# A change to a kernel

A Trainium2 kernel in Tile. Each change is traced through the code before it is run; then its result is given, and at the end why.

## The inputs

From the reference program:

~~~python
D_MODEL = 1024
BATCH = 1
SEQ = 2048
DEPTH = 1
CHUNK = 64
D_MIX = D_MODEL
HEAD_DIM = 64
N_HEADS_A = 8
N_HEADS_B = 8
D_A = N_HEADS_A * HEAD_DIM
D_B = N_HEADS_B * HEAD_DIM
SG_BLOCK = 128
Q_BLOCK = 128
D_FF = 2816
CONV_W = 3
EPS = 1e-6
D_IN = 2 * D_A + 3 * D_B + N_HEADS_B
kernel_name = "hymba_gmlp_fox_convffn"
_drawn_inputs = setup_inputs
def setup_inputs(seed: int = 0) -> dict:
    key = jax.random.key(seed)
    ks = jax.random.split(key, 14)
    L = DEPTH
    nrm = jax.random.normal
    return {
        "x": nrm(ks[0], (BATCH, SEQ, D_MODEL), jnp.float32),
        "norm_mix_g": 1.0 + 0.02 * nrm(ks[1], (L, D_MODEL), jnp.float32),
        "w_in": nrm(ks[2], (L, D_MODEL, D_IN), jnp.float32) * D_MODEL ** -0.5,
        "f_bias": 3.0 + 0.5 * nrm(ks[3], (L, N_HEADS_B), jnp.float32),
        "sg_ln_g": 1.0 + 0.02 * nrm(ks[4], (L, N_HEADS_A, HEAD_DIM), jnp.float32),
        "sg_w": nrm(ks[5], (L, N_HEADS_A, SG_BLOCK, SG_BLOCK), jnp.float32) * SG_BLOCK ** -0.5,
        "sg_b": 1.0 + 0.1 * nrm(ks[6], (L, N_HEADS_A, SG_BLOCK), jnp.float32),
        "w_out": nrm(ks[7], (L, D_MIX, D_MODEL), jnp.float32) * D_MIX ** -0.5,
        "norm_ffn_g": 1.0 + 0.02 * nrm(ks[8], (L, D_MODEL), jnp.float32),
        "w_up": nrm(ks[9], (L, D_MODEL, 2 * D_FF), jnp.float32) * D_MODEL ** -0.5,
        "w_conv": nrm(ks[10], (L, CONV_W, 2 * D_FF), jnp.float32) * CONV_W ** -0.5,
        "b_conv": 0.02 * nrm(ks[11], (L, 2 * D_FF), jnp.float32),
        "w_down": nrm(ks[12], (L, D_FF, D_MODEL), jnp.float32) * D_FF ** -0.5,
        "norm_final_g": 1.0 + 0.02 * nrm(ks[13], (D_MODEL,), jnp.float32),
    }
def setup_inputs(seed=0):
    import zlib
    import numpy as np
    out = dict(_drawn_inputs(seed))
    spreads = {}
    factors = {'norm_mix_g': 3.347,
     'sg_ln_g': 7.966,
     'norm_ffn_g': 12.255,
     'b_conv': 24.799,
     'norm_final_g': 20.645,
     'sg_b': 2.865}
    for name, (base, spread) in spreads.items():
        noise = np.random.default_rng([zlib.crc32(name.encode()), seed]).standard_normal(out[name].shape)
        drawn = base * np.exp(spread * noise) if base else spread * noise
        out[name] = __import__('jax').numpy.asarray(drawn.astype(out[name].dtype))
    for name, factor in factors.items():
        out[name] = (out[name] * factor).astype(out[name].dtype)
    return out
~~~

## The kernel

This version passes the check below.

~~~python
from contextlib import ExitStack
import concourse.bass as bass
import concourse.tile as tile
from concourse import mybir
from concourse.masks import make_identity
from concourse._compat import with_exitstack
F32 = mybir.dt.float32
F32R = mybir.dt.float32r
BF16 = mybir.dt.bfloat16
AF = mybir.ActivationFunctionType
ALU = mybir.AluOpType
AX = mybir.AxisListType
PSUM = bass.MemoryType.PSUM
DRAM = bass.MemoryType.DRAM
P = 128
S = 2048
D = 1024
KC = D // P
DFF = 2816
NF = DFF // P
HALF = 1024
TB = 512
EPS = 1e-6
BIG = 1e30
DEPTH = {"tp": 2, "raw": 2}
def f32(ap):
    return ap.bitcast(F32)
class Block:
    def __init__(self, ctx, tc, a):
        self.ctx, self.tc, self.nc, self.a = ctx, tc, tc.nc, a
        self.uid = 0
        self.bufs = {}
        self.depth = dict(DEPTH)
    def nm(self, s):
        self.uid += 1
        return f"{s}_{self.uid}"
    def til(self, pool, shape, dt, tag, bufs=None):
        n = self.bufs.setdefault((pool, tag), bufs or self.depth.get(tag))
        kw = {} if n is None else {"bufs": n}
        return pool.tile(shape, dt, tag=tag, name=self.nm(tag), **kw)
    def bufs_for(self, **kw):
        self.depth.update(kw)
    def cast_pool(self, out, in_):
        self.nc.gpsimd.tensor_scalar(out, in_, 1.0, 0.0, ALU.mult, ALU.add)
    def load_unit(self, src, inner, eng=None):
        nc = self.nc
        raw = self.til(self.wpool, [P, 1024], F32, "raw")
        hi = self.til(self.wpool, [P, 1024], F32R, "whi")
        lo = self.til(self.wpool, [P, 1024], F32R, "wlo")
        v = lambda t: t.rearrange("p (a b) -> p a b", b=inner)
        nc.sync.dma_start(v(raw), src)
        self.cast_pool(hi, raw)
        (eng or nc.vector).tensor_tensor(lo, raw, f32(hi), op=ALU.subtract)
        return v(hi), v(lo)
    def rms_scale(self, pool, src, junk):
        nc = self.nc
        ss = self.til(pool, [P, 1], F32, "ss")
        nc.scalar.activation(junk, src, AF.Square, accum_out=ss)
        rs = self.til(pool, [P, 1], F32, "rs")
        nc.vector.tensor_scalar(rs, ss, 1.0 / D, EPS, ALU.mult, ALU.add)
        r = self.til(pool, [P, 1], F32, "rstd")
        nc.gpsimd.tensor_tensor(r, rs, self.mhalf[:, 0:1], op=ALU.pow)
        return r
    def transpose_split(self, pp, tag, rows, c, g, hi, lo):
        nc = self.nc
        ps = self.til(pp, [P, TB], F32, tag)
        for i in range(4):
            nc.tensor.transpose(ps[:, i * P:(i + 1) * P], rows[i][:, c * P:(c + 1) * P], self.ident)
        if g is None:
            nc.scalar.activation(hi, ps, AF.Copy)
            nc.vector.tensor_tensor(lo, ps, f32(hi), op=ALU.subtract)
        else:
            nc.scalar.activation(hi, ps, AF.Copy, scale=g)
            nc.vector.scalar_tensor_tensor(lo, ps, g, f32(hi), op0=ALU.mult, op1=ALU.subtract)
    def mm3(self, ps, ah, al, bh, bl, first=True, last=True):
        n = len(ah)
        mm = self.nc.tensor.matmul
        for k in range(n):
            mm(ps, lhsT=ah[k], rhs=bh[k], start=first and k == 0, stop=False)
            mm(ps, lhsT=ah[k], rhs=bl[k], start=False, stop=False)
            mm(ps, lhsT=al[k], rhs=bh[k], start=False, stop=last and k == n - 1)
    def constants(self):
        nc, a = self.nc, self.a
        cp = self.cpool = self.ctx.enter_context(self.tc.tile_pool(name="const", bufs=1))
        self.ident = cp.tile([P, P], F32, name="ident")
        make_identity(nc, self.ident)
        self.mhalf = cp.tile([P, 64], F32, name="mhalf")
        nc.gpsimd.memset(self.mhalf, -0.5)
        self.colA = cp.tile([P, 112], F32, name="colA")
        self.colB = cp.tile([P, 96], F32, name="colB")
        self.halo = cp.tile([P, 2 * NF, 2], F32, name="halo")
        nc.gpsimd.memset(self.halo, 0.0)
        with self.tc.tile_pool(name="cst", bufs=1) as st, self.tc.tile_pool(name="cps", bufs=1, space=PSUM) as pp:
            r0 = st.tile([112, P], F32, name="r0")
            r1 = st.tile([96, P], F32, name="r1")
            cv = a["w_conv"][0].rearrange("w (c p) -> w c p", p=P)
            nc.sync.dma_start(r0[0:8, :], a["norm_mix_g"][0].rearrange("(c p) -> c p", p=P))
            nc.sync.dma_start(r0[8:16, :], a["norm_ffn_g"][0].rearrange("(c p) -> c p", p=P))
            nc.sync.dma_start(r0[16:24, :], a["sg_b"][0])
            nc.sync.dma_start(r0[24:68, :], cv[0])
            nc.sync.dma_start(r0[68:112, :], cv[1])
            nc.sync.dma_start(r1[0:44, :], cv[2])
            nc.sync.dma_start(r1[44:88, :], a["b_conv"][0].rearrange("(c p) -> c p", p=P))
            nc.sync.dma_start(r1[88:96, :], a["sg_b"][0])
            p0 = pp.tile([P, 112], F32, name="p0")
            p1 = pp.tile([P, 96], F32, name="p1")
            nc.tensor.transpose(p0, r0, self.ident[:112, :112])
            nc.tensor.transpose(p1, r1, self.ident[:96, :96])
            nc.vector.tensor_copy(self.colA, p0)
            nc.vector.tensor_copy(self.colB, p1)
        self.g_mix = self.colA[:, 0:8]
        self.g_ffn = self.colA[:, 8:16]
        self.sgb = self.colA[:, 16:24]
        self.cw0 = self.colA[:, 24:68]
        self.cw1 = self.colA[:, 68:112]
        self.cw2 = self.colB[:, 0:44]
        self.cb = self.colB[:, 44:88]
    def scratch(self):
        dp = self.ctx.enter_context(self.tc.tile_pool(name="dram", bufs=1, space=DRAM))
        t = lambda n, s: [dp.tile(s, F32, name=f"{n}{i}") for i in range(2)]
        self.qh = t("qh", [8, 64, HALF])
        self.ql = t("ql", [8, 64, HALF])
        self.kh = t("kh", [8, 64, HALF])
        self.kl = t("kl", [8, 64, HALF])
        self.cn = t("cn", [8, 2, HALF])
        self.cc = t("cc", [8, 2, HALF])
        self.vd = t("vd", [HALF, 8, P])
        self.mixh = [dp.tile([D, TB], F32, name=f"mixh{i}") for i in range(4)]
        self.mixl = [dp.tile([D, TB], F32, name=f"mixl{i}") for i in range(4)]
        self.x1 = [dp.tile([TB, D], F32, name=f"x1_{i}") for i in range(4)]
    def phase_a(self):
        tc = self.tc
        with ExitStack() as es:
            self.tpool = es.enter_context(tc.tile_pool(name="hT", bufs=2))
            sp = es.enter_context(tc.tile_pool(name="apool", bufs=2))
            kp = es.enter_context(tc.tile_pool(name="aconst", bufs=1))
            pp = es.enter_context(tc.tile_pool(name="aps", bufs=1, space=PSUM))
            self.a_consts(kp, sp, pp)
            hT = [self.a_norm(0, b, sp, pp) for b in range(2)]
            for half in range(2):
                hT = self.a_half(half, hT, sp, kp, pp)
    def a_consts(self, kp, sp, pp):
        nc, a = self.nc, self.a
        w_in = a["w_in"][0].rearrange("(c p) n -> p c n", p=P)
        self.w_in = w_in
        wfr = kp.tile([P, 8, 8], F32, name="wfr")
        nc.sync.dma_start(wfr, w_in[:, :, 2560:2568])
        self.wf = kp.tile([P, 8, 16], F32R, name="wf")
        nc.vector.tensor_copy(self.wf[:, :, 0:8], wfr)
        nc.vector.tensor_tensor(self.wf[:, :, 8:16], wfr, f32(self.wf[:, :, 0:8]), op=ALU.subtract)
        self.fb = kp.tile([P, 8], F32, name="fb")
        nc.sync.dma_start(self.fb, a["f_bias"].broadcast_to([P, 8]))
        self.lng = kp.tile([P, 512], F32, name="lng")
        nc.sync.dma_start(self.lng, a["sg_ln_g"].rearrange("l h d -> l (h d)").broadcast_to([P, 512]))
        self.tri = kp.tile([P, 896], F32R, name="tri")
        tf = self.til(sp, [P, 1024], F32, "x", 4)[:, 0:896]
        nc.gpsimd.memset(tf, 1.0)
        nc.gpsimd.affine_select(out=tf, in_=tf, compare_op=ALU.is_ge, fill=0.0, base=-384,
                                pattern=[[1, 896]], channel_multiplier=-1)
        nc.vector.tensor_copy(self.tri, tf)
        self.carry = kp.tile([8, 1], F32, name="carry")
        nc.gpsimd.memset(self.carry, 0.0)
        sw = self.til(sp, [P, 1024], F32, "x", 4)
        nc.sync.dma_start(sw.rearrange("t (h s) -> t h s", h=8), a["sg_w"][0].rearrange("h t s -> t h s"))
        nc.gpsimd.memset(sw.rearrange("t (h s) -> t h s", h=8)[0:64, :, 64:128], 0.0)
        self.swh = kp.tile([P, 8, P], F32R, name="swh")
        self.swl = kp.tile([P, 8, P], F32R, name="swl")
        for q in range(2):
            ps = self.til(pp, [P, TB], F32, "tp", 2)
            for i in range(4):
                h = q * 4 + i
                nc.tensor.transpose(ps[:, i * P:(i + 1) * P], sw[:, h * P:(h + 1) * P], self.ident)
            hi = self.swh[:, 4 * q:4 * q + 4, :].rearrange("p a b -> p (a b)")
            lo = self.swl[:, 4 * q:4 * q + 4, :].rearrange("p a b -> p (a b)")
            nc.scalar.activation(hi, ps, AF.Copy)
            nc.vector.tensor_tensor(lo, ps, f32(hi), op=ALU.subtract)
    def a_norm(self, half, blk, sp, pp):
        nc = self.nc
        xs = []
        for i in range(4):
            t0 = half * HALF + blk * TB + i * P
            x = self.til(sp, [P, D], F32, "x", 4)
            nc.sync.dma_start(x, self.a["x"][0, t0:t0 + P, :])
            junk = self.til(sp, [P, D], BF16, "ln", 4)
            r = self.rms_scale(sp, x, junk)
            nc.gpsimd.tensor_scalar(x, x, r, 0.0, ALU.mult, ALU.add)
            xs.append(x)
        hi = self.til(self.tpool, [P, KC, TB], F32R, "thi", 2)
        lo = self.til(self.tpool, [P, KC, TB], F32R, "tlo", 2)
        for c in range(KC):
            self.transpose_split(pp, "tp", xs, c, self.g_mix[:, c:c + 1], hi[:, c, :], lo[:, c, :])
        return hi, lo
    def a_half(self, half, hT, sp, kp, pp):
        nc = self.nc
        ch = lambda t, sl: [t[:, k, sl] for k in range(KC)]
        for b in range(2):
            self.a_forget(half, b, hT[b], sp, pp)
        for kind, col in (("k", 1536), ("q", 1024)):
            for c in range(4):
                wh, wl = self.load_unit(self.w_in[:, :, col + c * P:col + (c + 1) * P], P)
                for b in range(2):
                    ps = self.til(pp, [P, TB], F32, "mm", 4)
                    self.mm3(ps, ch(wh, slice(0, P)), ch(wl, slice(0, P)),
                             ch(hT[b][0], slice(0, TB)), ch(hT[b][1], slice(0, TB)))
                    hi = self.til(sp, [P, TB], F32R, "st", 6)
                    lo = self.til(sp, [P, TB], F32R, "st", 6)
                    sc = -0.125 if kind == "q" else 1.0
                    nc.scalar.activation(hi, ps, AF.Copy, scale=sc)
                    nc.vector.scalar_tensor_tensor(lo, ps, sc, f32(hi), op0=ALU.mult, op1=ALU.subtract)
                    dh, dl = (self.qh, self.ql) if kind == "q" else (self.kh, self.kl)
                    tsl = slice(b * TB, (b + 1) * TB)
                    nc.sync.dma_start(dh[half][2 * c:2 * c + 2, :, tsl].rearrange("h d t -> (h d) t"), f32(hi))
                    nc.sync.dma_start(dl[half][2 * c:2 * c + 2, :, tsl].rearrange("h d t -> (h d) t"), f32(lo))
        def token_major(col):
            us = [self.load_unit(self.w_in[:, 2 * j:2 * j + 2, col:col + 512], 512) for j in range(4)]
            wh = [us[k // 2][0][:, k % 2, :] for k in range(KC)]
            wl = [us[k // 2][1][:, k % 2, :] for k in range(KC)]
            for t in range(8):
                ps = self.til(pp, [P, TB], F32, "mm", 4)
                tsl = slice((t % 4) * P, (t % 4 + 1) * P)
                self.mm3(ps, ch(hT[t // 4][0], tsl), ch(hT[t // 4][1], tsl), wh, wl)
                yield t, ps
        for t, ps in token_major(2048):
            v = self.til(sp, [P, 8, P], F32R, "vst", 1)
            pv = ps.rearrange("p (h d) -> p h d", h=8)
            nc.scalar.activation(v[:, :, 0:64], pv, AF.Copy)
            nc.vector.tensor_tensor(v[:, :, 64:128], pv, f32(v[:, :, 0:64]), op=ALU.subtract)
            nc.sync.dma_start(self.vd[half][t * P:(t + 1) * P], f32(v))
        u = self.til(kp, [P, 8, TB], F32, "u", 1)
        for t, ps in token_major(0):
            nc.scalar.activation(u[:, t, :], ps, AF.Gelu)
        vh = vl = None
        nxt = []
        for t, ps in token_major(512):
            if t % 4 == 0:
                vh = self.til(kp, [P, 4, TB], F32R, "vnh", 1)
                vl = self.til(kp, [P, 4, TB], F32R, "vnl", 1)
            self.a_layernorm(ps, vh[:, t % 4, :], vl[:, t % 4, :], sp)
            if t % 4 == 3:
                if half == 0:
                    nxt.append(self.a_norm(1, t // 4, sp, pp))
                self.a_gate(u[:, t - 3:t + 1, :], vh, vl, pp)
                self.a_mix(half * 2 + t // 4, u[:, t - 3:t + 1, :], sp, pp)
        return nxt
    def a_mix(self, blk, u, sp, pp):
        for c in range(4):
            hi = self.til(sp, [P, TB], F32R, "st", 6)
            lo = self.til(sp, [P, TB], F32R, "st", 6)
            self.transpose_split(pp, "tp", [u[:, i, :] for i in range(4)], c, None, hi, lo)
            cs = slice(c * P, (c + 1) * P)
            self.nc.sync.dma_start(self.mixh[blk][cs, :], f32(hi))
            self.nc.sync.dma_start(self.mixl[blk][cs, :], f32(lo))
    def a_gate(self, u, vh, vl, pp):
        nc = self.nc
        for h in range(8):
            ps = self.til(pp, [P, 4, 64], F32, "gt", 2)
            hs = slice(h * 64, (h + 1) * 64)
            nc.tensor.matmul(ps, lhsT=self.swh[:, h, :], rhs=vh[:, :, hs], start=True, stop=False)
            nc.tensor.matmul(ps, lhsT=self.swh[:, h, :], rhs=vl[:, :, hs], start=False, stop=False)
            nc.tensor.matmul(ps, lhsT=self.swl[:, h, :], rhs=vh[:, :, hs], start=False, stop=True)
            nc.vector.scalar_tensor_tensor(u[:, :, hs], ps, self.sgb[:, h:h + 1], u[:, :, hs],
                                           op0=ALU.add, op1=ALU.mult)
    def a_layernorm(self, ps, vh, vl, sp):
        nc = self.nc
        h3 = lambda t: t.rearrange("p (h d) -> p h d", h=8)
        v = self.til(sp, [P, TB], F32, "ln", 4)
        nc.scalar.activation(v, ps, AF.Gelu)
        st = self.til(sp, [P, 8], F32, "lns", 6)
        nc.vector.tensor_reduce(st, h3(v), axis=AX.X, op=ALU.add)
        mu = self.til(sp, [P, 8], F32, "lns", 6)
        nc.vector.tensor_scalar(mu, st, 1.0 / 64, None, ALU.mult)
        bc = lambda t: t.unsqueeze(2).broadcast_to([P, 8, 64])
        nc.vector.tensor_tensor(h3(v), h3(v), bc(mu), op=ALU.subtract)
        sq = self.til(sp, [P, TB], F32, "ln", 4)
        nc.scalar.activation(sq, v, AF.Square)
        s2 = self.til(sp, [P, 8], F32, "lns", 6)
        nc.vector.tensor_reduce(s2, h3(sq), axis=AX.X, op=ALU.add)
        nc.vector.tensor_scalar(s2, s2, 1.0 / 64, EPS, ALU.mult, ALU.add)
        r = self.til(sp, [P, 8], F32, "lns", 6)
        nc.gpsimd.tensor_tensor(r, s2, self.mhalf[:, 0:8], op=ALU.pow)
        nc.vector.tensor_tensor(h3(v), h3(v), bc(r), op=ALU.mult)
        nc.gpsimd.tensor_tensor(v, v, self.lng, op=ALU.mult)
        self.cast_pool(vh, v)
        nc.vector.tensor_tensor(vl, v, f32(vh), op=ALU.subtract)
    def a_forget(self, half, b, hT, sp, pp):
        nc = self.nc
        pl = self.til(pp, [16, TB], F32, "gt", 2)
        for k in range(KC):
            nc.tensor.matmul(pl, lhsT=self.wf[:, k, :], rhs=hT[0][:, k, :], start=k == 0, stop=False)
            nc.tensor.matmul(pl, lhsT=self.wf[:, k, :], rhs=hT[1][:, k, :], start=False, stop=k == KC - 1)
        lg = self.til(sp, [16, TB], F32, "ln", 4)
        nc.scalar.activation(lg, pl, AF.Copy)
        pt = self.til(pp, [P, 4, 16], F32, "gt", 2)
        for i in range(4):
            nc.tensor.transpose(pt[:, i, :], lg[:, i * P:(i + 1) * P], self.ident[:16, :16])
        t = lambda: self.til(sp, [P, 4, 8], F32, "fs", 12)
        z0, z = t(), t()
        nc.vector.tensor_copy(z0, pt[:, :, 8:16])
        nc.vector.tensor_tensor(z, pt[:, :, 0:8], z0, op=ALU.add)
        nc.vector.tensor_tensor(z, z, self.fb.unsqueeze(1).broadcast_to([P, 4, 8]), op=ALU.add)
        az, e, u, d, ru, lu = t(), t(), t(), t(), t(), t()
        nc.scalar.activation(az, z, AF.Abs)
        nc.scalar.activation(e, az, AF.Exp, scale=-1.0)
        nc.vector.tensor_scalar(u, e, 1.0, None, ALU.add)
        nc.vector.scalar_tensor_tensor(d, u, -1.0, e, op0=ALU.add, op1=ALU.subtract)
        nc.vector.reciprocal(ru, u)
        nc.vector.tensor_tensor(d, d, ru, op=ALU.mult)
        nc.scalar.activation(lu, u, AF.Ln)
        nc.vector.tensor_tensor(lu, lu, d, op=ALU.subtract)
        nc.vector.scalar_tensor_tensor(lu, z, 0.0, lu, op0=ALU.min, op1=ALU.subtract)
        lh = self.til(sp, [P, 4, 8], F32R, "fr", 4)
        ll = self.til(sp, [P, 4, 8], F32R, "fr", 4)
        nc.vector.tensor_copy(lh, lu)
        nc.vector.tensor_tensor(ll, lu, f32(lh), op=ALU.subtract)
        pc = self.til(pp, [8, TB], F32, "gt", 2)
        for i in range(4):
            w = self.tri[:, 384 - P * i:384 - P * i + TB]
            nc.tensor.matmul(pc, lhsT=lh[:, i, :], rhs=w, start=i == 0, stop=False)
            nc.tensor.matmul(pc, lhsT=ll[:, i, :], rhs=w, start=False, stop=i == 3)
        c = self.til(sp, [8, TB], F32, "ln", 4)
        nc.vector.tensor_scalar(c, pc, self.carry, None, ALU.add)
        nc.vector.tensor_copy(self.carry, c[:, TB - 1:TB])
        tsl = slice(b * TB, (b + 1) * TB)
        for sc, dst in ((1.0, self.cc), (-1.0, self.cn)):
            rh = self.til(sp, [8, TB], F32R, "st", 6)
            rl = self.til(sp, [8, TB], F32R, "st", 6)
            nc.scalar.activation(rh, c, AF.Copy, scale=sc)
            nc.vector.scalar_tensor_tensor(rl, c, sc, f32(rh), op0=ALU.mult, op1=ALU.subtract)
            nc.sync.dma_start(dst[half][:, 0, tsl], f32(rh))
            nc.sync.dma_start(dst[half][:, 1, tsl], f32(rl))
    def phase_bc(self):
        tc = self.tc
        with ExitStack() as es:
            cp = es.enter_context(tc.tile_pool(name="cpool", bufs=1))
            pp = es.enter_context(tc.tile_pool(name="bcps", bufs=1, space=PSUM))
            with ExitStack() as eb:
                bp = eb.enter_context(tc.tile_pool(name="bpool", bufs=1))
                kp = eb.enter_context(tc.tile_pool(name="bconst", bufs=1))
                self.b_consts(kp)
                for _ in self.b_half(0, bp, pp):
                    pass
                fill = self.c_half(0, cp, pp)
                for _ in self.b_half(1, bp, pp):
                    next(fill, None)
                for _ in fill:
                    pass
            for _ in self.c_half(1, cp, pp):
                pass
    def b_consts(self, kp):
        nc = self.nc
        self.nrow = 10
        self.bufs_for(s=3, t=2, o=1, mm=2)
        mask = self.mask = kp.tile([P, TB], F32, name="mask")
        nc.gpsimd.memset(mask, 0.0)
        nc.gpsimd.affine_select(out=mask, in_=mask, compare_op=ALU.is_ge, fill=BIG, base=384,
                                pattern=[[-1, TB]], channel_multiplier=1)
        self.M1 = [kp.tile([P, TB], F32R, name=f"m1_{j}") for j in range(6)]
        self.T1 = [kp.tile([P, TB], F32R, name=f"t1_{i}") for i in range(2)]
        self.nm1 = self.nt1 = 0
        for m in self.M1:
            nc.gpsimd.memset(f32(m[64:128, :]), 0.0)
            nc.sync.dma_start(f32(m[66:68, :]), self.ones_d)
        for t in self.T1:
            nc.gpsimd.memset(f32(t[64:128, :]), 0.0)
            nc.gpsimd.memset(f32(t[64:66, :]), 1.0)
    def b_half(self, half, bp, pp):
        nc = self.nc
        for h in range(8):
            M1, M2, V = [], [], []
            for j in range(2 * half + 2):
                hf, sl = j // 2, slice((j % 2) * TB, (j % 2 + 1) * TB)
                m1 = self.M1[self.nm1 % 6]
                self.nm1 += 1
                nc.sync.dma_start(f32(m1[0:64, :]), self.kh[hf][h, :, sl])
                nc.sync.dma_start(f32(m1[64:66, :]), self.cc[hf][h, :, sl])
                m2 = self.til(bp, [P, TB], F32R, "m2", 6)
                nc.sync.dma_start(f32(m2[0:64, :]), self.kh[hf][h, :, sl])
                nc.sync.dma_start(f32(m2[64:128, :]), self.kl[hf][h, :, sl])
                v = self.til(bp, [P, 4, P], F32R, "v", 6)
                nc.sync.dma_start(f32(v), self.vd[hf][sl, h, :].rearrange("(c p) d -> p c d", p=P))
                M1.append(m1)
                M2.append(m2)
                V.append(v)
            for tb in (2 * half, 2 * half + 1):
                self.b_piece(h, tb, self.T1[self.nt1 % 2], M1, M2, V, bp, pp)
                self.nt1 += 1
                yield
    def b_piece(self, h, tb, t1, M1, M2, V, bp, pp):
        nc = self.nc
        hf, sl = tb // 2, slice((tb % 2) * TB, (tb % 2 + 1) * TB)
        nc.sync.dma_start(f32(t1[0:64, :]), self.qh[hf][h, :, sl])
        nc.sync.dma_start(f32(t1[66:68, :]), self.cn[hf][h, :, sl])
        t2 = self.til(bp, [P, TB], F32R, "t2", 2)
        nc.sync.dma_start(f32(t2[0:64, :]), self.ql[hf][h, :, sl])
        nc.sync.dma_start(f32(t2[64:128, :]), self.qh[hf][h, :, sl])
        rows = []
        for tt in range(4):
            ts = slice(tt * P, (tt + 1) * P)
            N = tb * TB + (tt + 1) * P
            row = [self.til(bp, [P, HALF], F32, "row", self.nrow) for _ in range(0, N, HALF)]
            mn = self.til(bp, [P, 4], F32, "mn", 6)
            for sb in range(tb + 1):
                n = TB if sb < tb else (tt + 1) * P
                ps = self.til(pp, [P, TB], F32, "s")
                nc.tensor.matmul(ps[:, :n], lhsT=t1[:, ts], rhs=M1[sb][:, :n], start=True, stop=False)
                nc.tensor.matmul(ps[:, :n], lhsT=t2[:, ts], rhs=M2[sb][:, :n], start=False, stop=True)
                init = mn[:, sb - 1:sb] if sb else 3.0e38
                o = (sb % 2) * TB
                dst = row[sb // 2][:, o:o + n]
                if sb < tb:
                    nc.vector.tensor_scalar(dst, ps, 1.0, init, ALU.mult, ALU.min, accum_out=mn[:, sb:sb + 1])
                else:
                    o = 384 - tt * P
                    nc.vector.tensor_tensor_reduce(dst, ps[:, :n], self.mask[:, o:], 1.0, init,
                                                   ALU.add, ALU.min, mn[:, sb:sb + 1])
            sm = self.til(bp, [P, 4], F32, "sm", 6)
            for i, r in enumerate(row):
                n = min(HALF, N - i * HALF)
                nc.scalar.activation(r[:, :n], r[:, :n], AF.Exp, scale=-1.0, bias=mn[:, tb:tb + 1],
                                     accum_out=sm[:, i:i + 1])
            tot = sm[:, 0:1]
            if len(row) == 2:
                tot = sm[:, 2:3]
                nc.vector.tensor_tensor(tot, sm[:, 0:1], sm[:, 1:2], op=ALU.add)
            nc.vector.reciprocal(sm[:, 3:4], tot)
            for i, r in enumerate(row):
                n = min(HALF, N - i * HALF)
                nc.gpsimd.tensor_scalar(r[:, :n], r[:, :n], sm[:, 3:4], 0.0, ALU.mult, ALU.add)
            rows.append(row)
        po = self.til(pp, [P, TB], F32, "o")
        ns = 4 * tb + 4
        for sc in range(ns):
            j = max(0, sc - 4 * tb)
            pt = self.til(pp, [P, TB], F32, "t")
            for tt in range(j, 4):
                nc.tensor.transpose(pt[:, tt * P:(tt + 1) * P],
                                    rows[tt][sc // 8][:, (sc % 8) * P:(sc % 8 + 1) * P], self.ident)
            ph = self.til(bp, [P, TB], F32R, "ph", 3)
            pl = self.til(bp, [P, TB], F32R, "pl", 3)
            c = slice(j * P, TB)
            nc.scalar.activation(ph[:, c], pt[:, c], AF.Copy)
            nc.vector.tensor_tensor(pl[:, c], pt[:, c], f32(ph[:, c]), op=ALU.subtract)
            v = V[sc // 4][:, sc % 4, :]
            nc.tensor.matmul(po[:, c], lhsT=v, rhs=ph[:, c], start=sc == 0, stop=False)
            nc.tensor.matmul(po[:, c], lhsT=v, rhs=pl[:, c], start=False, stop=sc == ns - 1)
        tmp = self.til(bp, [64, TB], F32, "tmp", 1)
        nc.scalar.activation(tmp, po[64:128, :], AF.Copy)
        nc.vector.tensor_tensor(tmp, po[0:64, :], tmp, op=ALU.add)
        oh = self.til(bp, [64, TB], F32R, "oh", 1)
        ol = self.til(bp, [64, TB], F32R, "ol", 1)
        self.cast_pool(oh, tmp)
        nc.gpsimd.tensor_tensor(ol, tmp, f32(oh), op=ALU.subtract)
        cs = slice(512 + h * 64, 512 + (h + 1) * 64)
        nc.sync.dma_start(self.mixh[tb][cs, :], f32(oh))
        nc.sync.dma_start(self.mixl[tb][cs, :], f32(ol))
    def c_half(self, half, cp, pp):
        nc = self.nc
        w_out = self.a["w_out"][0].rearrange("(c p) n -> p c n", p=P)
        for blk in (2 * half, 2 * half + 1):
            mh, ml = [], []
            for k in range(0, KC, 2):
                ks = slice(k * P, (k + 2) * P)
                for lst, src, tag in ((mh, self.mixh, "mhi"), (ml, self.mixl, "mlo")):
                    m = self.til(cp, [P, 2, TB], F32R, tag, 5)
                    nc.sync.dma_start(f32(m), src[blk][ks, :].rearrange("(c p) t -> p c t", p=P))
                    lst += [m[:, 0, :], m[:, 1, :]]
            for col in range(2):
                cs = slice(col * 512, (col + 1) * 512)
                us = [self.load_unit(w_out[:, 2 * j:2 * j + 2, cs], 512, nc.gpsimd) for j in range(4)]
                wh = [us[k // 2][0][:, k % 2, :] for k in range(KC)]
                wl = [us[k // 2][1][:, k % 2, :] for k in range(KC)]
                for t in range(4):
                    ts = slice(t * P, (t + 1) * P)
                    t0 = blk * TB + t * P
                    x = self.til(cp, [P, TB], F32, "x1", 3)
                    nc.sync.dma_start(x, self.a["x"][0, t0:t0 + P, cs])
                    ps = self.til(pp, [P, TB], F32, "mm")
                    self.mm3(ps, [m[:, ts] for m in mh], [m[:, ts] for m in ml], wh, wl)
                    nc.vector.tensor_tensor(x, ps, x, op=ALU.add)
                    nc.sync.dma_start(self.x1[blk][ts, cs], x)
                    yield
    def phase_d(self):
        tc = self.tc
        with ExitStack() as es:
            self.tpool = es.enter_context(tc.tile_pool(name="hT2", bufs=2))
            self.accp = es.enter_context(tc.tile_pool(name="acc", bufs=8))
            dp = es.enter_context(tc.tile_pool(name="dpool", bufs=1))
            pp = es.enter_context(tc.tile_pool(name="dps", bufs=1, space=PSUM))
            self.gfin = self.til(dp, [P, D], F32, "gfin", 1)
            self.nc.sync.dma_start(self.gfin, self.a["norm_final_g"].unsqueeze(0).broadcast_to([P, D]))
            self.bufs_for(mm=3, dn=3, tp=2)
            hT = [self.d_norm(0, b, dp, pp) for b in range(2)]
            for half in range(2):
                hT = self.d_half(half, hT, dp, pp)
    def d_norm(self, half, b, dp, pp):
        nc = self.nc
        rows = []
        for i in range(4):
            x = self.til(dp, [P, D], F32, "h2", 4)
            nc.sync.dma_start(x, self.x1[2 * half + b][i * P:(i + 1) * P, :])
            junk = self.til(dp, [P, D], BF16, "a", 4)
            r = self.rms_scale(dp, x, junk)
            nc.gpsimd.tensor_scalar(x, x, r, 0.0, ALU.mult, ALU.add)
            rows.append(x)
        hi = self.til(self.tpool, [P, KC, TB], F32R, "thi", 2)
        lo = self.til(self.tpool, [P, KC, TB], F32R, "tlo", 2)
        for c in range(KC):
            self.transpose_split(pp, "tp", rows, c, self.g_ffn[:, c:c + 1], hi[:, c, :], lo[:, c, :])
        return hi, lo
    def d_up(self, f, wg, wv, hT, b, dp, pp):
        nc = self.nc
        outs = []
        for ch, (wh, wl) in ((f, wg), (NF + f, wv)):
            ps = self.til(pp, [P, TB], F32, "mm")
            self.mm3(ps, [wh[:, k, :] for k in range(KC)], [wl[:, k, :] for k in range(KC)],
                     [hT[b][0][:, k, :] for k in range(KC)], [hT[b][1][:, k, :] for k in range(KC)])
            t = self.til(dp, [P, TB], F32, "t", 4)
            a = self.til(dp, [P, TB + 2], F32, "a", 4)
            cc = slice(ch, ch + 1)
            nc.scalar.activation(a[:, 2:TB + 2], ps, AF.Copy)
            nc.vector.tensor_copy(a[:, 0:2], self.halo[:, ch, :])
            nc.vector.tensor_copy(self.halo[:, ch, :], a[:, TB:TB + 2])
            nc.scalar.activation(t, ps, AF.Identity, scale=self.cw2[:, cc], bias=self.cb[:, cc])
            nc.vector.scalar_tensor_tensor(t, a[:, 1:TB + 1], self.cw1[:, cc], t, op0=ALU.mult, op1=ALU.add)
            nc.vector.scalar_tensor_tensor(t, a[:, 0:TB], self.cw0[:, cc], t, op0=ALU.mult, op1=ALU.add)
            outs.append(t)
        g, v = outs
        nc.scalar.activation(g, g, AF.Silu)
        nc.vector.tensor_tensor(v, g, v, op=ALU.mult)
        hi = self.til(dp, [P, TB], F32R, "ahi", 6)
        lo = self.til(dp, [P, TB], F32R, "alo", 6)
        self.cast_pool(hi, v)
        nc.vector.tensor_tensor(lo, v, f32(hi), op=ALU.subtract)
        return hi, lo
    def d_down(self, act, dn, acc, pp):
        nc = self.nc
        G = len(act)
        for t in range(4):
            ts = slice(t * P, (t + 1) * P)
            for col in range(2):
                cs = slice(col * 512, (col + 1) * 512)
                ps = self.til(pp, [P, TB], F32, "dn")
                self.mm3(ps, [a[0][:, ts] for a in act], [a[1][:, ts] for a in act],
                         [d[0][:, 0, cs] for d in dn], [d[1][:, 0, cs] for d in dn])
                ac = acc[t][:, cs]
                nc.vector.tensor_tensor(ac, ps, ac, op=ALU.add)
    def d_half(self, half, hT, dp, pp):
        nc = self.nc
        w_up = self.a["w_up"][0].rearrange("(c p) n -> p c n", p=P)
        w_down = self.a["w_down"][0].rearrange("(f p) n -> p f n", p=P)
        acc = []
        for t in range(8):
            x = self.til(self.accp, [P, D], F32, "acc")
            nc.sync.dma_start(x, self.x1[2 * half + t // 4][(t % 4) * P:(t % 4 + 1) * P, :])
            acc.append(x)
        G = 2
        late = None
        nxt = []
        for f0 in range(0, NF, G):
            act = [[], []]
            for f in range(f0, f0 + G):
                wg = self.load_unit(w_up[:, :, f * P:(f + 1) * P], P)
                wv = self.load_unit(w_up[:, :, DFF + f * P:DFF + (f + 1) * P], P)
                for b in range(2):
                    act[b].append(self.d_up(f, wg, wv, hT, b, dp, pp))
                    if late:
                        late()
                        late = None
                    if half == 0 and f == NF - 1:
                        nxt.append(self.d_norm(1, b, dp, pp))
            dn = [self.load_unit(w_down[:, f:f + 1, :], D) for f in range(f0, f0 + G)]
            self.d_down(act[0], dn, acc[0:4], pp)
            late = lambda a=act[1], d=dn: self.d_down(a, d, acc[4:8], pp)
        late()
        for t in range(8):
            t0 = half * HALF + t * P
            o = self.til(dp, [P, D], F32, "h2", 4)
            r = self.rms_scale(dp, acc[t], o)
            nc.vector.scalar_tensor_tensor(o, acc[t], r, self.gfin, op0=ALU.mult, op1=ALU.mult)
            nc.sync.dma_start(self.out[t0:t0 + P, :], o)
        return nxt
@with_exitstack
def block_kernel(ctx, tc, ins, out):
    nc = tc.nc
    b = Block(ctx, tc, ins)
    b.out = out[0]
    b.constants()
    b.scratch()
    dp = ctx.enter_context(tc.tile_pool(name="dram1", bufs=1, space=DRAM))
    b.ones_d = dp.tile([2, TB], F32, name="ones_d")
    with tc.tile_pool(name="onesp", bufs=1) as op:
        ones = op.tile([2, TB], F32, name="ones")
        nc.gpsimd.memset(ones, 1.0)
        nc.sync.dma_start(b.ones_d, ones)
    b.wpool = ctx.enter_context(tc.tile_pool(name="wpool", bufs=5))
    b.phase_a()
    b.phase_bc()
    b.phase_d()
_INS = ["x", "norm_mix_g", "w_in", "f_bias", "sg_ln_g", "sg_w", "sg_b", "w_out",
        "norm_ffn_g", "w_up", "w_conv", "b_conv", "w_down", "norm_final_g"]
def kernel(**inputs):
    import numpy as _np
    import concourse.bacc as _bacc
    import concourse.tile as _tile
    from concourse import mybir as _mybir
    from concourse.bass_utils import run_bass_kernel_spmd as _run
    nc = _bacc.Bacc("TRN2", target_bir_lowering=False, num_devices=1)
    arrays, args = {}, {}
    for name in _INS:
        v = _np.ascontiguousarray(_np.asarray(inputs[name]))
        arrays[f"in_{name}_dram"] = v
        args[name] = nc.dram_tensor(f"in_{name}_dram", v.shape, _mybir.dt.from_np(v.dtype), kind="ExternalInput").ap()
    out = nc.dram_tensor("out_0_dram", (1, S, D), _mybir.dt.float32, kind="ExternalOutput").ap()
    with _tile.TileContext(nc) as tc:
        block_kernel(tc, args, out)
    r = _run(nc, [arrays], core_ids=[0])
    return r.results[0]["out_0_dram"]
~~~

## The check

Each version is built for the chip and then run in the instruction-level simulator with its race detector on. The run must end, and the outputs must be finite and agree with the reference within bounds. A version can fail by a data race, a semaphore race, a deadlock, NaN or inf, wrong values, a read of memory that it has not written, or a refusal by the build. The simulator fills memory that was never written with NaN and refuses most reads of bytes that still belong to an earlier tile. Tile gives a tile its slot at its first write; tiles of one tag take their slots in the order in which the code first writes them, while other ready work may be reordered; a deadlock over slots is found when the kernel is built.

## Change 1, to the kernel above

~~~diff
--- before.py
+++ after.py
@@ -118,10 +118,8 @@
     def scratch(self):
         dp = self.ctx.enter_context(self.tc.tile_pool(name="dram", bufs=1, space=DRAM))
         t = lambda n, s: [dp.tile(s, F32, name=f"{n}{i}") for i in range(2)]
-        self.qh = t("qh", [8, 64, HALF])
-        self.ql = t("ql", [8, 64, HALF])
-        self.kh = t("kh", [8, 64, HALF])
-        self.kl = t("kl", [8, 64, HALF])
+        for n in ("qh", "ql", "kh", "kl"):
+            setattr(self, n, t(n, [512, HALF]))
         self.cn = t("cn", [8, 2, HALF])
         self.cc = t("cc", [8, 2, HALF])
         self.vd = t("vd", [HALF, 8, P])
@@ -204,13 +202,12 @@
                              ch(hT[b][0], slice(0, TB)), ch(hT[b][1], slice(0, TB)))
                     hi = self.til(sp, [P, TB], F32R, "st", 6)
                     lo = self.til(sp, [P, TB], F32R, "st", 6)
-                    sc = -0.125 if kind == "q" else 1.0
+                    sc = 0.125 if kind == "q" else 1.0
                     nc.scalar.activation(hi, ps, AF.Copy, scale=sc)
                     nc.vector.scalar_tensor_tensor(lo, ps, sc, f32(hi), op0=ALU.mult, op1=ALU.subtract)
-                    dh, dl = (self.qh, self.ql) if kind == "q" else (self.kh, self.kl)
-                    tsl = slice(b * TB, (b + 1) * TB)
-                    nc.sync.dma_start(dh[half][2 * c:2 * c + 2, :, tsl].rearrange("h d t -> (h d) t"), f32(hi))
-                    nc.sync.dma_start(dl[half][2 * c:2 * c + 2, :, tsl].rearrange("h d t -> (h d) t"), f32(lo))
+                    dst = (self.qh, self.ql) if kind == "q" else (self.kh, self.kl)
+                    for d, r in zip(dst, (hi, lo)):
+                        nc.sync.dma_start(d[half][c * P:(c + 1) * P, b * TB:(b + 1) * TB], f32(r))
         def token_major(col):
             us = [self.load_unit(self.w_in[:, 2 * j:2 * j + 2, col:col + 512], 512) for j in range(4)]
             wh = [us[k // 2][0][:, k % 2, :] for k in range(KC)]
@@ -337,6 +334,7 @@
                 bp = eb.enter_context(tc.tile_pool(name="bpool", bufs=1))
                 kp = eb.enter_context(tc.tile_pool(name="bconst", bufs=1))
                 self.b_consts(kp)
+                self.bufs_for(s=4, x=1, o=1, mm=2)
                 for _ in self.b_half(0, bp, pp):
                     pass
                 fill = self.c_half(0, cp, pp)
@@ -348,104 +346,149 @@
                 pass
     def b_consts(self, kp):
         nc = self.nc
-        self.nrow = 10
-        self.bufs_for(s=3, t=2, o=1, mm=2)
         mask = self.mask = kp.tile([P, TB], F32, name="mask")
         nc.gpsimd.memset(mask, 0.0)
-        nc.gpsimd.affine_select(out=mask, in_=mask, compare_op=ALU.is_ge, fill=BIG, base=384,
+        nc.gpsimd.affine_select(out=mask, in_=mask, compare_op=ALU.is_ge, fill=-BIG, base=384,
                                 pattern=[[-1, TB]], channel_multiplier=1)
-        self.M1 = [kp.tile([P, TB], F32R, name=f"m1_{j}") for j in range(6)]
-        self.T1 = [kp.tile([P, TB], F32R, name=f"t1_{i}") for i in range(2)]
+        self.maskT = kp.tile([P, P], F32, name="maskT")
+        nc.gpsimd.memset(self.maskT, 0.0)
+        nc.gpsimd.affine_select(out=self.maskT, in_=self.maskT, compare_op=ALU.is_ge, fill=-BIG, base=0,
+                                pattern=[[1, P]], channel_multiplier=-1)
+        self.rowsel = kp.tile([8, 4, P], F32, name="rowsel")
+        nc.gpsimd.memset(self.rowsel, 1.0)
+        for base, mult in ((0, 1), (1, -1)):
+            nc.gpsimd.affine_select(out=self.rowsel, in_=self.rowsel, compare_op=ALU.is_ge, fill=0.0, base=base,
+                                    pattern=[[-2 * mult, 4], [0, P]], channel_multiplier=mult)
+        ones = kp.tile([P, 64], F32, name="ones64")
+        nc.gpsimd.memset(ones, 1.0)
+        self.ones_r = kp.tile([P, 64], F32R, name="ones_r")
+        nc.vector.tensor_copy(self.ones_r, ones)
+        self.M1 = [kp.tile([P, HALF], F32R, name=f"m1_{j}") for j in range(4)]
+        self.T1 = [kp.tile([P, TB], F32R, name=f"t1_{i}") for i in range(3)]
         self.nm1 = self.nt1 = 0
         for m in self.M1:
             nc.gpsimd.memset(f32(m[64:128, :]), 0.0)
-            nc.sync.dma_start(f32(m[66:68, :]), self.ones_d)
+            nc.gpsimd.memset(f32(m[64:66, :]), 1.0)
+            nc.gpsimd.memset(f32(m[96:104, :]), 1.0)
         for t in self.T1:
             nc.gpsimd.memset(f32(t[64:128, :]), 0.0)
-            nc.gpsimd.memset(f32(t[64:66, :]), 1.0)
+            nc.sync.dma_start(f32(t[66:68, :]), self.ones_d)
     def b_half(self, half, bp, pp):
-        nc = self.nc
+        todo = None
         for h in range(8):
-            M1, M2, V = [], [], []
-            for j in range(2 * half + 2):
-                hf, sl = j // 2, slice((j % 2) * TB, (j % 2 + 1) * TB)
-                m1 = self.M1[self.nm1 % 6]
-                self.nm1 += 1
-                nc.sync.dma_start(f32(m1[0:64, :]), self.kh[hf][h, :, sl])
-                nc.sync.dma_start(f32(m1[64:66, :]), self.cc[hf][h, :, sl])
-                m2 = self.til(bp, [P, TB], F32R, "m2", 6)
-                nc.sync.dma_start(f32(m2[0:64, :]), self.kh[hf][h, :, sl])
-                nc.sync.dma_start(f32(m2[64:128, :]), self.kl[hf][h, :, sl])
-                v = self.til(bp, [P, 4, P], F32R, "v", 6)
-                nc.sync.dma_start(f32(v), self.vd[hf][sl, h, :].rearrange("(c p) d -> p c d", p=P))
-                M1.append(m1)
-                M2.append(m2)
-                V.append(v)
+            kv = [self.b_keys(h, j, bp) for j in range(half + 1)]
             for tb in (2 * half, 2 * half + 1):
-                self.b_piece(h, tb, self.T1[self.nt1 % 2], M1, M2, V, bp, pp)
-                self.nt1 += 1
-                yield
-    def b_piece(self, h, tb, t1, M1, M2, V, bp, pp):
+                q = self.b_max(h, tb, kv, bp, pp)
+                if todo:
+                    self.b_mix(*todo, bp, pp)
+                    yield
+                todo = (h, tb, kv, q)
+        self.b_mix(*todo, bp, pp)
+        yield
+    def b_keys(self, h, j, bp):
+        nc = self.nc
+        m1 = self.M1[self.nm1 % 4]
+        self.nm1 += 1
+        hs = slice(h * 64, (h + 1) * 64)
+        nc.sync.dma_start(f32(m1[0:64, :]), self.kh[j][hs, :])
+        nc.sync.dma_start(f32(m1[66:68, :]), self.cn[j][h])
+        m2 = self.til(bp, [P, HALF], F32R, "m2", 4)
+        nc.sync.dma_start(f32(m2[0:64, :]), self.kh[j][hs, :])
+        nc.sync.dma_start(f32(m2[64:128, :]), self.kl[j][hs, :])
+        v = self.til(bp, [P, 8, P], F32R, "v", 4)
+        nc.sync.dma_start(f32(v), self.vd[j][:, h, :].rearrange("(c p) d -> p c d", p=P))
+        return m1, m2, v
+    def b_max(self, h, tb, kv, bp, pp):
         nc = self.nc
         hf, sl = tb // 2, slice((tb % 2) * TB, (tb % 2 + 1) * TB)
-        nc.sync.dma_start(f32(t1[0:64, :]), self.qh[hf][h, :, sl])
-        nc.sync.dma_start(f32(t1[66:68, :]), self.cn[hf][h, :, sl])
-        t2 = self.til(bp, [P, TB], F32R, "t2", 2)
-        nc.sync.dma_start(f32(t2[0:64, :]), self.ql[hf][h, :, sl])
-        nc.sync.dma_start(f32(t2[64:128, :]), self.qh[hf][h, :, sl])
-        rows = []
+        t1 = self.T1[self.nt1 % 3]
+        self.nt1 += 1
+        hs = slice(h * 64, (h + 1) * 64)
+        nc.sync.dma_start(f32(t1[0:64, :]), self.qh[hf][hs, sl])
+        nc.sync.dma_start(f32(t1[64:66, :]), self.cc[hf][h, :, sl])
+        t2 = self.til(bp, [P, TB], F32R, "t2", 3)
+        nc.sync.dma_start(f32(t2[0:64, :]), self.ql[hf][hs, sl])
+        nc.sync.dma_start(f32(t2[64:128, :]), self.qh[hf][hs, sl])
+        mx = self.til(bp, [P, 4], F32, "mx", 3)
         for tt in range(4):
             ts = slice(tt * P, (tt + 1) * P)
-            N = tb * TB + (tt + 1) * P
-            row = [self.til(bp, [P, HALF], F32, "row", self.nrow) for _ in range(0, N, HALF)]
-            mn = self.til(bp, [P, 4], F32, "mn", 6)
+            part = self.til(bp, [P, 4], F32, "part", 4)
             for sb in range(tb + 1):
                 n = TB if sb < tb else (tt + 1) * P
+                o = (sb % 2) * TB
+                m1, m2, _ = kv[sb // 2]
                 ps = self.til(pp, [P, TB], F32, "s")
-                nc.tensor.matmul(ps[:, :n], lhsT=t1[:, ts], rhs=M1[sb][:, :n], start=True, stop=False)
-                nc.tensor.matmul(ps[:, :n], lhsT=t2[:, ts], rhs=M2[sb][:, :n], start=False, stop=True)
-                init = mn[:, sb - 1:sb] if sb else 3.0e38
-                o = (sb % 2) * TB
-                dst = row[sb // 2][:, o:o + n]
+                nc.tensor.matmul(ps[:, :n], lhsT=t1[0:96, ts], rhs=m1[0:96, o:o + n], start=True, stop=False)
+                nc.tensor.matmul(ps[:, :n], lhsT=t2[:, ts], rhs=m2[:, o:o + n], start=False, stop=True)
+                dst = mx[:, tt:tt + 1] if tb == 0 else part[:, sb:sb + 1]
                 if sb < tb:
-                    nc.vector.tensor_scalar(dst, ps, 1.0, init, ALU.mult, ALU.min, accum_out=mn[:, sb:sb + 1])
+                    nc.vector.tensor_reduce(dst, ps, axis=AX.X, op=ALU.max)
                 else:
-                    o = 384 - tt * P
-                    nc.vector.tensor_tensor_reduce(dst, ps[:, :n], self.mask[:, o:], 1.0, init,
-                                                   ALU.add, ALU.min, mn[:, sb:sb + 1])
-            sm = self.til(bp, [P, 4], F32, "sm", 6)
-            for i, r in enumerate(row):
-                n = min(HALF, N - i * HALF)
-                nc.scalar.activation(r[:, :n], r[:, :n], AF.Exp, scale=-1.0, bias=mn[:, tb:tb + 1],
-                                     accum_out=sm[:, i:i + 1])
-            tot = sm[:, 0:1]
-            if len(row) == 2:
-                tot = sm[:, 2:3]
-                nc.vector.tensor_tensor(tot, sm[:, 0:1], sm[:, 1:2], op=ALU.add)
-            nc.vector.reciprocal(sm[:, 3:4], tot)
-            for i, r in enumerate(row):
-                n = min(HALF, N - i * HALF)
-                nc.gpsimd.tensor_scalar(r[:, :n], r[:, :n], sm[:, 3:4], 0.0, ALU.mult, ALU.add)
-            rows.append(row)
+                    junk = self.til(bp, [P, TB], BF16, "junk", 1)
+                    nc.vector.tensor_tensor_reduce(junk[:, :n], ps[:, :n], self.mask[:, 384 - tt * P:], 1.0, -3.0e38,
+                                                   ALU.add, ALU.max, dst)
+            if tb:
+                nc.vector.tensor_reduce(mx[:, tt:tt + 1], part[:, 0:tb + 1], axis=AX.X, op=ALU.max)
+        m8 = self.til(bp, [P, 4, 2], F32R, "m8", 2)
+        nc.vector.tensor_scalar(m8[:, :, 0], mx, -1.0, None, ALU.mult)
+        nc.vector.scalar_tensor_tensor(m8[:, :, 1], mx, -1.0, f32(m8[:, :, 0]), op0=ALU.mult, op1=ALU.subtract)
+        pm = self.til(pp, [8, P], F32, "x")
+        nc.tensor.transpose(pm, f32(m8).rearrange("p a b -> p (a b)"), self.ident)
+        nc.vector.tensor_tensor(t1[96:104, :].rearrange("p (a b) -> p a b", a=4),
+                                pm.unsqueeze(1).broadcast_to([8, 4, P]), self.rowsel, op=ALU.mult)
+        return t1, t2
+    def b_mix(self, h, tb, kv, q, bp, pp):
+        nc = self.nc
+        t1, t2 = q
         po = self.til(pp, [P, TB], F32, "o")
         ns = 4 * tb + 4
+        late = []
+        acc = None
+        def pv():
+            sc, c, ph, pl = late.pop(0)
+            v = kv[sc // 8][2][:, sc % 8, :]
+            nc.tensor.matmul(po[:, c], lhsT=v, rhs=ph[:, c], start=sc == 0, stop=False)
+            nc.tensor.matmul(po[:, c], lhsT=v, rhs=pl[:, c], start=False, stop=sc == ns - 1)
         for sc in range(ns):
             j = max(0, sc - 4 * tb)
-            pt = self.til(pp, [P, TB], F32, "t")
-            for tt in range(j, 4):
-                nc.tensor.transpose(pt[:, tt * P:(tt + 1) * P],
-                                    rows[tt][sc // 8][:, (sc % 8) * P:(sc % 8 + 1) * P], self.ident)
+            c = slice(j * P, TB)
+            m1, m2, _ = kv[sc // 8]
+            ks = slice((sc % 8) * P, (sc % 8 + 1) * P)
+            ps = self.til(pp, [P, TB], F32, "s")
+            nc.tensor.matmul(ps[:, c], lhsT=m1[:, ks], rhs=t1[:, c], start=True, stop=False)
+            nc.tensor.matmul(ps[:, c], lhsT=m2[:, ks], rhs=t2[:, c], start=False, stop=True)
+            if sc == 0:
+                e = acc = self.til(bp, [P, TB], F32, "acc", 2)
+            else:
+                e = self.til(bp, [P, TB], F32, "e", 3)
+            if sc >= 4 * tb:
+                d = ps[:, j * P:(j + 1) * P]
+                nc.vector.tensor_tensor(d, d, self.maskT, op=ALU.add)
+            nc.scalar.activation(e[:, c], ps[:, c], AF.Exp)
             ph = self.til(bp, [P, TB], F32R, "ph", 3)
             pl = self.til(bp, [P, TB], F32R, "pl", 3)
-            c = slice(j * P, TB)
-            nc.scalar.activation(ph[:, c], pt[:, c], AF.Copy)
-            nc.vector.tensor_tensor(pl[:, c], pt[:, c], f32(ph[:, c]), op=ALU.subtract)
-            v = V[sc // 4][:, sc % 4, :]
-            nc.tensor.matmul(po[:, c], lhsT=v, rhs=ph[:, c], start=sc == 0, stop=False)
-            nc.tensor.matmul(po[:, c], lhsT=v, rhs=pl[:, c], start=False, stop=sc == ns - 1)
+            nc.scalar.activation(ph[:, c], e[:, c], AF.Copy)
+            nc.vector.tensor_tensor(pl[:, c], e[:, c], f32(ph[:, c]), op=ALU.subtract)
+            if sc:
+                nc.gpsimd.tensor_tensor(acc[:, c], acc[:, c], e[:, c], op=ALU.add)
+            late.append((sc, c, ph, pl))
+            if len(late) > 1:
+                pv()
+        while late:
+            pv()
+        ah = self.til(bp, [P, TB], F32R, "ph", 3)
+        al = self.til(bp, [P, TB], F32R, "pl", 3)
+        nc.scalar.activation(ah, acc, AF.Copy)
+        nc.vector.tensor_tensor(al, acc, f32(ah), op=ALU.subtract)
+        pr = self.til(pp, [64, TB], F32, "x")
+        nc.tensor.matmul(pr, lhsT=self.ones_r, rhs=ah, start=True, stop=False)
+        nc.tensor.matmul(pr, lhsT=self.ones_r, rhs=al, start=False, stop=True)
+        rc = self.til(bp, [64, TB], F32, "rc", 1)
+        nc.vector.reciprocal(rc, pr)
         tmp = self.til(bp, [64, TB], F32, "tmp", 1)
         nc.scalar.activation(tmp, po[64:128, :], AF.Copy)
         nc.vector.tensor_tensor(tmp, po[0:64, :], tmp, op=ALU.add)
+        nc.gpsimd.tensor_tensor(tmp, tmp, rc, op=ALU.mult)
         oh = self.til(bp, [64, TB], F32R, "oh", 1)
         ol = self.til(bp, [64, TB], F32R, "ol", 1)
         self.cast_pool(oh, tmp)
~~~

### Trace

1. Hunks in order.
   - `scratch`: qh, ql, kh and kl become `[512, HALF]` DRAM tiles.
   - `a_half`: the q scale changes sign, and the stores index rows `c*P:(c+1)*P`.
   - `phase_bc`: `bufs_for(s=4, x=1, o=1, mm=2)` after `b_consts`.
   - `b_consts`: mask sign, new `maskT`, `rowsel`, `ones_r`; M1 is 4 × `[P, HALF]`, T1 is 3 × `[P, TB]`, with changed constant rows.
   - `b_half`: split into `b_keys`, `b_max` and `b_mix`, delayed by one piece. New tags: mx, part, m8, junk, acc, e, rc; PSUM tags s, x, o.
   - `b_piece` and its row buffers go.

2. DRAM indices. The old store of heads 2c and 2c+1 flattened "(h d)", so row = h*64+d. For c=0 the rows are 0..127, for c=3 they are 384..511. The reader uses `hs = slice(h * 64, (h + 1) * 64)`; h=7 gives 448..511. `setattr(self, n, t(n, ...))` binds the same four names, and phase A writes all columns (b=0,1) of both halves before phase B.

3. Sign algebra. Q is now +q/8. T1 rows 64:66 receive `self.cc` of the query, and M1 rows 64:66 are 1, giving +c_t. T1 rows 66:68 are ones from `ones_d` `[2, TB]`, and M1 rows 66:68 receive `self.cn[j][h]`, `[2, 1024]`, giving -c_s. The sum qk/8 + c_t - c_s is exactly the negative of the old stored quantity, and the old one was used with `scale=-1.0`. `m2` holds kh over kl and `t2` holds ql over qh, so the cross terms ql·kh + qh·kl are kept.

4. Are all 128 rows of M1 and T1 written before the full-height matmul in `b_mix`? M1: 0:64 by DMA, 64:128 zeroed, then 64:66 and 96:104 set to 1, 66:68 by DMA. T1: 0:64 and 64:66 by DMA, 64:128 zeroed, 66:68 ones, 96:104 by the Vector write. Rows 68:96 and 104:128 are zero on both sides. Memsets start at 64 and 96; the starts at 66 are DMAs only. No NaN source here.

5. Does a stale max from an earlier use of the same T1 enter the new max? `lhsT=t1[0:96, ts], rhs=m1[0:96, o:o + n]` stops before row 96, so no. K=96 is a height the passing code already transposes (`r1` has 96 rows).

6. `rowsel`. m8 is `[P, 4, 2]`, so after the transpose row r = 2*tt + part. First select: r - 2a >= 0. Second (base 1, mult -1): 1 - r + 2a >= 0. Both hold for r in {2a, 2a+1}. For r=0 only a=0; for r=7 only a=3. The product writes t1[96+r, a*128+i] = pm[r,i] in its own block and 0 elsewhere; the eight ones in M1 then sum hi + lo of -max for each query.
   Operands: pm is one PSUM input at partition 0, rowsel SBUF at partition 0, output SBUF at 96. Only one SBUF tensor input exists, so the Vector quadrant hang in the Trainium skill's VectorE page, which needs two SBUF inputs, does not arise.

7. Masks. `mask`: keep if 384 + p - i >= 0. With offset 384 - 128tt this is p + 128tt - col >= 0, causal; width is 128(tt+1) = n for tt=0 (128) and tt=3 (512). `maskT`: partition is key, free is query, keep i - p >= 0. In `b_mix`, sc = 4*tb + j masks columns j*P..(j+1)*P, and later columns are wholly causal. The addition of -1e30 makes Exp give 0; other exponents are at most about 0, so no inf.

8. Max loop. tb=0: one sb, the reduce goes straight into `mx[:, tt]`. tb=1: sb=0 reduces into part 0, sb=1 with mask into part 1, then a reduce over `part[:, 0:2]`. tb=3: o = 0, 512, 0, 512 with kv[0], kv[0], kv[1], kv[1], part 0:4. The accumulator is F32 although `junk` is BF16; `junk` is never read. Any rounding in max cancels in the quotient. For tb=0 `part` is created but never written or read; it takes no slot since a slot comes at the first write.

9. `b_mix` for tb=0: sc=0..3, c = 0:512, 128:512, 256:512, 384:512. sc=0 writes acc over all 512 columns and starts po over all 512; later sc use `start=False` on columns already started. `late` holds one entry across trips, so pv order is 0, 1, 2, 3, and start precedes the rest. For tb=3, ns=16; sc=15 uses kv[1], chunk 7, inside `[P, 8, P]`.
   PSUM rule from the Trainium skill's PSUM page: first_mm clears the bits of a bank. Each `s`, `x` and `o` tile is alone in its bank, so no open group is cleared by another.

10. The Vector addition into `ps` after the closed group is an F32 PSUM write with one PSUM input; legal. Could it collide with the Exp on ScalarE in that bank? They touch the same tile, so Tile orders them. GpSimd touches only acc, e, tmp, rc, oh, ol, all SBUF.

11. Denominator: acc gathers every e, ah + al split, `ones_r` `[128, 64]` sums over keys into 64 rows of pr, and rc is `[64, TB]`. tmp = po[0:64] + po[64:128], since v is hi|lo in its last dim, then times rc. Acc is positive for each query, because its own max contributes about 1; the reciprocal is finite.

12. Slots. Half 1: head h takes m2, v and M1 twice. At head h+1 two more are taken while head h's last piece is pending: 4 live of 4. At head h+2 the first `b_keys` comes after the mix of (h, 3), which was issued during head h+1's first piece, so the slots are free without a wait on later work. T1 and t2: 3, with at most 2 pending. ph and pl: 3, with one held in `late`, and the final ah, al after it empties. `x`=1: pm ends at the rowsel product before pr is written. `o`=1: the mixes are sequential. No circular wait over any tag.

13. Does `bufs_for` arrive in time after moving? `b_consts` makes no `til` call, so s, x, o and mm are set before first use. Banks: 4+1+1+2 = 8 of 8. Phase D sets mm, dn and tp anew in a new pool; its tag acc has no depth entry and keeps bufs=8, and `t` is explicit.

14. SBUF, KiB: wpool 48, const about 2, cpool 46, bconst 27 (M1 16, T1 6, masks and rowsel about 5), bpool about 69 (m2 16, v 16, t2 6, junk 1, acc 4, e 6, ph 6, pl 6, rc/tmp/oh/ol 8). About 192 against roughly 208; the removed rows alone were 40.

15. Generators: half 1 of `b_half` yields 15 times in the loop and once after, 16; `c_half(0)` has 16 trips. `c_half(0)` starts after half 0 is exhausted, including its last `b_mix`, so mixh[0:2] are written first. The rest of `fill` is drained either way.

16. Weighing. Nothing found fails. The riskiest new access is the Vector write to `t1[96:104, :]`, read by the full-height matmul in `b_mix`; `rowsel` and the `0:96` slices close its values, and Tile's tracking of the T1 tile closes its order. Residual risk lies in builder checks of `tensor_tensor_reduce` with a BF16 output, and in the unused `part` tiles. The forecast is a pass.

Verdict before the run: it passes the check (chance of passing: 82 in 100).

### Result

The version passed the check.

## Why change 1 passed

A near version deadlocked:

~~~text
DeadlockException: Deadlock detected!
Tile m2_1619_6755 (needed by I-6756, InstDMACopy from kernel.py::392) is waiting for a slot of tag 'm2' of pool 'bpool' (bufs=3); all of that tag's slots are held by m2_1483_6343, m2_1485_6349, m2_1617_6749.
Tile v_1620_6757 (needed by I-6758, InstDMACopy from kernel.py::394) is waiting for a slot of tag 'v' of pool 'bpool' (bufs=3); all of that tag's slots are held by v_1484_6345, v_1486_6351, v_1618_6751.
Tile t2_1809_7371 (needed by I-7372, InstDMACopy from kernel.py::404) is waiting for a slot of tag 't2' of pool 'bpool' (bufs=3); all of that tag's slots are held by t2_1511_6426, t2_1621_6761, t2_1719_7076.
[cut]
~~~

From that version to this one (the hunks that bear on the fault; 5 others are left out):

~~~diff
--- before.py
+++ after.py
@@ -361,5 +364,5 @@
         self.ones_r = kp.tile([P, 64], F32R, name="ones_r")
         nc.vector.tensor_copy(self.ones_r, ones)
-        self.M1 = [kp.tile([P, HALF], F32R, name=f"m1_{j}") for j in range(3)]
+        self.M1 = [kp.tile([P, HALF], F32R, name=f"m1_{j}") for j in range(4)]
         self.T1 = [kp.tile([P, TB], F32R, name=f"t1_{i}") for i in range(3)]
         self.nm1 = self.nt1 = 0
@@ -385,11 +388,13 @@
     def b_keys(self, h, j, bp):
         nc = self.nc
-        m1 = self.M1[self.nm1 % 3]
+        m1 = self.M1[self.nm1 % 4]
         self.nm1 += 1
-        nc.sync.dma_start(f32(m1[0:64, :]), self.ks[j][h, 0:64, :])
+        hs = slice(h * 64, (h + 1) * 64)
+        nc.sync.dma_start(f32(m1[0:64, :]), self.kh[j][hs, :])
         nc.sync.dma_start(f32(m1[66:68, :]), self.cn[j][h])
-        m2 = self.til(bp, [P, HALF], F32R, "m2", 3)
-        nc.sync.dma_start(f32(m2), self.ks[j][h])
-        v = self.til(bp, [P, 8, P], F32R, "v", 3)
+        m2 = self.til(bp, [P, HALF], F32R, "m2", 4)
+        nc.sync.dma_start(f32(m2[0:64, :]), self.kh[j][hs, :])
+        nc.sync.dma_start(f32(m2[64:128, :]), self.kl[j][hs, :])
+        v = self.til(bp, [P, 8, P], F32R, "v", 4)
         nc.sync.dma_start(f32(v), self.vd[j][:, h, :].rearrange("(c p) d -> p c d", p=P))
         return m1, m2, v
~~~

The tightest place is half 1 of `b_half`, which loads the next head's keys before the previous head's last `b_mix`. `kv = [self.b_keys(h, j, bp) for j in range(half + 1)]` takes two `m2` and two `v` tiles per head. When head h+1 loads, `todo` still holds head h's two, so four are live. `"m2", 4` and `"v", 4` give exactly four; the next two come after that pending `b_mix`.

The near version has 3. Its message shows `m2_1619_6755` waiting while `m2_1483_6343`, `m2_1485_6349` (by their numbers likely head h's) and `m2_1617_6749` (likely the first of head h+1) hold the slots; `v` shows the same. Head h's two free only at the pending `b_mix`, which the code puts after the first `b_max` of head h+1; the third frees only later, at head h+1's own mixes. Tag `s` tiles are first written in code order, and that `b_max` needs the missing tile: a cycle. The `t2` wait is likely a consequence.

`self.nm1 % 4` matters likewise. With three M1 tiles, head h+1's second load would overwrite head h's first before its last `b_mix` reads it (not run alone).

The deciding rule, slots going by first write in code order, is Tile's; the counts come from the code and message. The simulator pass settles nothing about the chip.

The trace in hindsight. The forecast was right. Step 12 decided it: "4 live of 4" for m2, v and M1 in half 1, freed because the mix of (h, 3) is issued during head h+1's first piece. The near version, one slot short, deadlocks at that count. Recounted: 8 PSUM banks, 16 yields against 16 `c_half` trips, and about 192 KiB of SBUF. Step 16 ranked the write to `t1[96:104, :]` as riskiest, although the exact fit in step 12 had no spare slot. The run settles step 16's two doubts for the build: the BF16 output of `tensor_tensor_reduce` and the unwritten `part` tiles are accepted.

To carry over. When a piece's second stage is delayed past the next piece's loads, count the tiles live at the widest trip (here two per head times two heads) against each tag's `bufs` and against each hand-rotated list such as `M1`.
